# A change to a kernel

A Trainium2 kernel in raw Bass. Each change is traced through the code before it is run; then its result is given, and at the end why.

## The inputs

From the reference program:

~~~python
D_MODEL = 2048
BATCH = 1
SEQ = 256
DEPTH = 1
MIX_WIDTH = D_MODEL
ATT_HEADS = 8
ATT_HEAD_DIM = (MIX_WIDTH // 2) // ATT_HEADS
ATT_WIDTH = ATT_HEADS * ATT_HEAD_DIM
DILATED_CONFIGS = ((128, 1), (512, 4), (2048, 16))
RET_HEADS = 8
RET_V_DIM = (MIX_WIDTH - ATT_WIDTH) // RET_HEADS
RET_K_DIM = RET_V_DIM // 2
RET_QK_WIDTH = RET_HEADS * RET_K_DIM
RET_WIDTH = RET_HEADS * RET_V_DIM
RET_CHUNK = 128
IN_WIDTHS = (ATT_WIDTH, ATT_WIDTH, ATT_WIDTH, RET_QK_WIDTH, RET_QK_WIDTH, RET_WIDTH, RET_WIDTH)
IN_WIDTH = sum(IN_WIDTHS)
IN_SPLITS = tuple(int(i) for i in np.cumsum(IN_WIDTHS)[:-1])
D_FF = ((8 * D_MODEL // 3 + 255) // 256) * 256
N_ADA = 9
EPS = 1e-6
kernel_name = 'hybrid_dilated_attn_retention_macaron_adaln'
_drawn_inputs = setup_inputs
def setup_inputs(seed: int = 0) -> dict:
    key = jax.random.key(seed)
    ks = jax.random.split(key, 16)
    D = D_MODEL
    f32 = jnp.float32
    def nrm(k, shape, scale):
        return jax.random.normal(k, shape, f32) * scale
    def gain(k):
        return 1.0 + 0.01 * jax.random.normal(k, (DEPTH, D), f32)
    return {
        'x': jax.random.normal(ks[0], (BATCH, SEQ, D), f32),
        'c': jax.random.normal(ks[1], (BATCH, D), f32),
        'w_ada': nrm(ks[2], (DEPTH, D, N_ADA * D), 0.5 * D ** -0.5),
        'b_ada': nrm(ks[3], (DEPTH, N_ADA * D), 0.01),
        'g_ffn1': gain(ks[4]),
        'w1_gate': nrm(ks[5], (DEPTH, D, D_FF), D ** -0.5),
        'w1_up': nrm(ks[6], (DEPTH, D, D_FF), D ** -0.5),
        'w1_down': nrm(ks[7], (DEPTH, D_FF, D), D_FF ** -0.5),
        'g_mix': gain(ks[8]),
        'w_in': nrm(ks[9], (DEPTH, D, IN_WIDTH), D ** -0.5),
        'w_out': nrm(ks[10], (DEPTH, MIX_WIDTH, D), MIX_WIDTH ** -0.5),
        'g_ffn2': gain(ks[11]),
        'w2_gate': nrm(ks[12], (DEPTH, D, D_FF), D ** -0.5),
        'w2_up': nrm(ks[13], (DEPTH, D, D_FF), D ** -0.5),
        'w2_down': nrm(ks[14], (DEPTH, D_FF, D), D_FF ** -0.5),
        'g_final': 1.0 + 0.01 * jax.random.normal(ks[15], (D,), f32),
    }
def setup_inputs(seed=0):
    import zlib
    import numpy as np
    out = dict(_drawn_inputs(seed))
    spreads = {}
    factors = {'b_ada': 5.944, 'g_ffn1': 8.0, 'g_mix': 8.0, 'g_ffn2': 8.0, 'g_final': 5.49}
    for name, (base, spread) in spreads.items():
        noise = np.random.default_rng([zlib.crc32(name.encode()), seed]).standard_normal(out[name].shape)
        drawn = base * np.exp(spread * noise) if base else spread * noise
        out[name] = __import__('jax').numpy.asarray(drawn.astype(out[name].dtype))
    for name, factor in factors.items():
        out[name] = (out[name] * factor).astype(out[name].dtype)
    return out
~~~

## The kernel

This version passes the check below. Parts that the changes do not touch are left out, as marked.

~~~python
from contextlib import ExitStack
import numpy as np
import concourse.bass as bass
import concourse.mybir as mybir
F32 = mybir.dt.float32
F32R = mybir.dt.float32r
BF16 = mybir.dt.bfloat16
ALU = mybir.AluOpType
ACT = mybir.ActivationFunctionType
AX = mybir.AxisListType
P = 128
T = 256
D = 2048
DT = D // P
FF = 5632
GW = 512
NT = GW // P
KC = 2
CH = KC * GW
RING = 4
HEADS = 8
DK = 64
MIX_IN = 6144
EPS = 1e-6
ATT_SCALE = 128 ** -0.5
RET_SCALE = DK ** -0.5
NEG = -1.0e30
BODIES = FF // GW
FA = 6
EARLY = 4
LATE = 2
SLICES = DT // KC
SET = 4
GATES = (2, 5, 8)
AQ, AK, AV, RQ, RK, RV, RG = 0, 8, 16, 24, 28, 32, 40
class Group:
    def __init__(self, kind, n, side, chunks, ahead=None, tile0=0, column=0, parted=0, early_side=None):
        self.kind, self.n, self.side, self.chunks, self.count = kind, n, side, list(chunks), len(chunks)
        self.first, self.last = self.chunks[0], self.chunks[-1]
        self.ahead, self.tile0, self.column = ahead, tile0, column
        self.parted, self.early_side = parted, early_side
GATE, UP, DOWN, IN, OUT = "gate", "up", "down", "in", "out"
def early_steps():
    sets = [(8, 9, 10, 11), (4, 5, 6, 7), (0, 1, 2, 3)]
    order = [(0, 0, 0), (0, 1, 0), (1, 0, 0), (0, 1, 1), (1, 1, 0), (1, 0, 1), (1, 1, 1), (1, 0, 2), (1, 1, 2),
             (2, 0, 0), (2, 0, 1), (2, 0, 2), (1, 1, 3), (2, 0, 3), (1, 1, 4), (2, 1, 0), (2, 1, 1), (2, 1, 2), (2, 1, 3)]
    order += [(2, half, s) for s in range(4, SLICES) for half in range(2)]
    return [(g, s) for n, half, s in order for g in sets[n][2 * half:2 * half + 2]]
STEPS = early_steps()
# ... lines 50 to 52 left out
    def add(kind, side, count, first, tile0=0, column=0, early=(), early_side=None):
        g = Group(kind, numbers[kind], side, [*early, *range(first, first + count)], held.get(side), tile0, column,
                  len(early), early_side)
        numbers[kind] += 1
        held[side] = g
        groups.append(g)
# ... lines 59 to 90 left out
GROUPS, MARKS = plan()
WHOLE, PARTED, LATER = GROUPS[:SET], GROUPS[SET:3 * SET], GROUPS[SET:]
ASIDE = sorted(PARTED, key=lambda g: g.chunks[g.parted - 1])
OPEN_END = len(STEPS)
OPEN_W = OPEN_END - 4
CHUNKS = MARKS["end"]
NORM_AT = {1: MARKS["in"] - 1, 2: MARKS["ffn2"] - 1, 3: CHUNKS - 1}
TAIL = 4
QUARTERS = ((0, 0), (0, 1), (1, 0), (1, 1), (0, 2), (1, 2), (0, 3), (1, 3))
UNITS = ((0, 0, 2), (0, 2, 2), (0, 4, 4), (1, 0, 2), (1, 2, 2), (1, 4, 4), (0, 8, 4), (1, 8, 4), (0, 12, 4), (1, 12, 4))
NU = len(UNITS)
FREED = {q: max(i for i, (t, k, _) in enumerate(UNITS) if QUARTERS.index((t, k // 4)) == q - 4) + 1 for q in range(4, 8)}
HEADS_FROM = MARKS["in"] + 35
ROT_AT = (MARKS["in"] + 57, MARKS["in"] + 65)
RET_FROM = MARKS["in"] + 71
ADA_ORDER = ([16 * v + k for s in range(SLICES) for v in (1, 0) for k in (2 * s, 2 * s + 1)]
             + [16 * v + k for v in (2, 4, 3, 5, 7, 6, 8) for k in range(DT)])
ADA_PACE = ((OPEN_W + 2, 0), (MARKS["in"] - 8, 82), (MARKS["in"] + 6, 82), (MARKS["in"] + 33, 91),
            (MARKS["out"], 91), (MARKS["out"] + 20, 96), (MARKS["ffn2"] + 10, 96), (MARKS["ffn2"] + 78, 112))
def ada_chunks():
    at = []
    for (c0, n0), (c1, n1) in zip(ADA_PACE, ADA_PACE[1:]):
        at += [c0 + (c1 - c0) * (i + 1) // (n1 - n0) - 1 for i in range(n1 - n0)]
    return at
ADA_AT = ada_chunks()
ADA_EARLY = SLICES * 4
LOW_UNTIL = PARTED[5].last - 8
ADA_LOW = sum(at <= LOW_UNTIL for at in ADA_AT)
def vector_done(v):
    return ADA_AT[max(i for i, m in enumerate(ADA_ORDER) if m // DT == v) - ADA_EARLY]
def schedule():
    table = {}
    def put(chunk, *stages):
        table.setdefault(chunk, []).extend(stages)
# ... lines 125 to 129 left out
        def units(name, *numbers):
            return [(name, (n, u)) for u in numbers]
# ... lines 132 to 149 left out
    for g in GROUPS:
        e = g.last
        if g.kind == GATE:
            put(e, ("silu", g.n))
        elif g.kind == UP:
            put(e, ("product", g.n))
            turn = e + 2 if g not in WHOLE else OPEN_END + 2 * g.n
            put(turn, ("turn_hid", g.n))
            put(turn + 1, ("hid_lo", g.n))
        elif g.kind == IN:
            put(e, ("in_keep", g.n))
        else:
            n = next((n for n, c in NORM_AT.items() if c - 4 * g.count < e <= c), None)
            if e not in NORM_AT.values():
                put(e, ("residual", res))
                if n is not None:
                    put(e, ("squares", 4 * n + g.column))
                    if n == 3:
                        put(e + 2, ("final_gain", g.column))
                    if g.column == 2:
                        put(e + 2, ("partial", n))
            else:
                boundary(n, res)
            res += 1
    for i, g in enumerate(PARTED):
        put(g.ahead.last + (0 if g.kind == GATE else 2), ("restore", i))
    h0 = HEADS_FROM
    for h in range(HEADS):
        put(h0 + 3 * h, ("turn_qk", h))
        put(h0 + 3 * h + 1, ("scores", h), ("mask", h))
        put(h0 + 3 * h + 2, ("exp", h))
        put(h0 + 3 * h + 3, ("probs", h))
        put(h0 + 3 * h + 4, ("turn_p", h))
        put(h0 + 3 * h + 5, ("attend", h), ("split_att", h))
    for i, c in enumerate(ROT_AT):
        put(c, ("rotate", i))
    for j in range(4):
        put(ROT_AT[1] + 2 + j, ("turn_qk", HEADS + j))
    for h in range(HEADS):
        put(RET_FROM + 2 * h, ("ret_scores", h))
        put(RET_FROM + 2 * h + 1, ("ret_out", h))
        put(RET_FROM + 2 * h + 2, ("stats", h))
    put(RET_FROM + 9, ("std", 0))
    for h in range(4):
        put(RET_FROM + 11 + h, ("norm_o", h))
    put(RET_FROM + 17, ("std", 1), ("silu_g", 0))
    for p in range(2):
        put(RET_FROM + 18 + p, ("gated", 2 * p), ("gated", 2 * p + 1))
        put(RET_FROM + 19 + p, ("turn_y", p))
        put(RET_FROM + 20 + p, ("split_ret", p))
    for h in range(4, 8):
        put(RET_FROM + 17 + h // 2, ("norm_o", h))
    for p in range(2, 4):
        put(RET_FROM + 25, *([("silu_g", 1)] if p == 2 else []), ("gated", 2 * p), ("gated", 2 * p + 1))
        put(RET_FROM + 25 + p, ("turn_y", p))
        put(RET_FROM + 25 + p, ("split_ret", p))
    return table
SCHEDULE = schedule()
def ring():
    extra = {NORM_AT[n] + 1 + i: RING + i for n in (1, 2) for i in range(2)}
    slot, before, user, turn = [], [], {}, 0
    for c in range(CHUNKS):
        if c in extra:
            at = extra[c]
        else:
            at, turn = turn % RING, turn + 1
        slot.append(at)
        before.append(user.get(at))
        user[at] = c
    return slot, before
SLOT, BEFORE = ring()
def opening():
    order = [("ada", 0), ("ada", 1), ("inverse", 0), ("ada", 2), ("ada", 3), ("scale", 0), ("w", 0), ("low", 0)]
# ... lines 223 to 237 left out
OPENING = opening()
def ada_done(c):
    return ADA_EARLY + sum(at <= c for at in ADA_AT)
TABLE = [("ident", P), ("eps", 2), ("cos", T), ("sin", T), ("mask", 3 * P), ("count", 3 * P), ("decay", HEADS * T)]
EARLY_COLS = sum(n for _, n in TABLE[:2])
def tables():
    i = np.arange(P)
    part = {"ident": np.eye(P), "eps": np.full((P, 2), EPS)}
    angle = np.repeat(np.float32(1.0) / (np.float32(10000.0) ** np.linspace(0, 1, DK // 2, dtype=np.float32)), 2)
    at = np.arange(T, dtype=np.float32).reshape(2, P).T[:, :, None]
    theta = (at * angle[i % DK][None, None, :]).astype(np.float32).astype(np.float64)
    sign = np.where(i % 2 == 0, -1.0, 1.0)
    part["cos"], part["sin"] = np.cos(theta).reshape(P, T), (np.sin(theta) * sign).reshape(P, T)
# ... lines 251 to 254 left out
    far = np.arange(T)[None, :] - i[:, None]
    log_g = np.log(1.0 - 2.0 ** (-5.0 - np.arange(HEADS)))
    part["decay"] = np.concatenate(
        [np.where(far >= 0, np.exp(np.maximum(far, 0) * lg) * RET_SCALE, 0.0) for lg in log_g], 1)
    return np.concatenate([part[n] for n, _ in TABLE], 1).astype(np.float32)
def build(nc, x_in, c_in, w_ada, b_ada, gains_in, g_final, w_all, table_in_hbm, out_t):
    with ExitStack() as ctx:
        def sb(name, shape, dt=F32):
            return ctx.enter_context(nc.sbuf_tensor(name, shape, dt))
        def sem(name):
            return ctx.enter_context(nc.semaphore(name))
        gate_hbm = nc.dram_tensor("gate_rows", (3, D), F32).ap()
        HID_BYTES = FA * NT * 2 * T * 4
# ... lines 268 to 274 left out
        raw = sb("w_raw", [P, RING, CH])
        s0 = sb("scratch0", [P, 2 * GW])
        s1 = sb("scratch1", [P, 2 * GW])
        s2 = sb("scratch2", [P, 2 * GW])
        s3 = sb("scratch3", [P, 2 * GW])
        tab = sb("table", [P, table_in_hbm.shape[1]])
        ada = sb("ada", [P, 9 * DT])
# ... lines 282 to 292 left out
        rinv = sb("inverse_root", [P, 2])
        var = sb("var", [P, 3, 2 * HEADS])
        mv = sb("mean_var", [P, 2 * HEADS, 2])
        stats = sb("stats", [P, 2, 6])
        mx = sb("score_max", [P, 2, 2])
        nmx = sb("neg_max", [P, 2, 2])
# ... lines 299 to 305 left out
        hid = nc.alloc_sbuf_tensor_at("hidden", [P, FA * NT, 2 * T], F32R, offset=low)
        proj = nc.alloc_sbuf_tensor_at("projections", [P, MIX_IN // P, T], F32, offset=low)
        proj_r = nc.alloc_sbuf_tensor_at("projections_split", [P, MIX_IN // P, T], F32R, offset=low)
        ada_early = nc.alloc_sbuf_tensor_at("ada_early", [P, EARLY, D], F32, offset=low)
        xnt = nc.alloc_sbuf_tensor_at("x_turned", [P, DT, T], F32, offset=low + EARLY * D * 4)
        ada_low = nc.alloc_sbuf_tensor_at("ada_raw_low", [P, LATE, D], F32, offset=low + EARLY * D * 4)
        ps = ctx.enter_context(nc.psum_tensor("banks", [P, 8, 512], F32))
# ... lines 313 to 317 left out
        mask, count = tb["mask"], tb["count"]
        junk = s0[:, :].bitcast(BF16)
        c_in_sem = sem("c_in")
        ident_in = sem("ident_in")
# ... lines 322 to 330 left out
        early_in = [sem(f"early_in{i}") for i in range(EARLY)]
        ada_in = [sem(f"ada_in{i}") for i in range(LATE)]
        c_ready = sem("c_ready")
        hi_ready = sem("hi_ready")
        lo_ready = sem("lo_ready")
        w_free = sem("w_free")
        ada_step = sem("ada_step")
        gate_ready = sem("gate_ready")
        gate_out = sem("gate_out")
        gate_in = sem("gate_in")
        silu_ready = sem("silu_ready")
        hid_f32 = sem("hid_f32")
        hid_turned = sem("hid_turned")
        hid_hi = sem("hid_hi")
        hid_ready = sem("hid_ready")
        in_kept = sem("in_kept")
        res_free = sem("res_free")
        res_step = sem("res_step")
        sq_ready = sem("sq_ready")
        part_ready = sem("part_ready")
        rinv_ready = sem("rinv_ready")
        half_done = sem("half_done")
        mod_hi = sem("mod_hi")
        gained = sem("gained")
        root_ready = sem("root_ready")
        scl_ready = sem("scl_ready")
        xn_ready = sem("xn_ready")
        xt_done = sem("xt_done")
        xt_kept = sem("xt_kept")
        mod_f32 = sem("mod_f32")
        mod_ready = sem("mod_ready")
        dve_step = sem("dve_step")
        qk_turned = sem("qk_turned")
        qk_kept = sem("qk_kept")
        g_silu = sem("g_silu")
        rot_kept = sem("rot_kept")
        ra_done = sem("ra_done")
        ra_kept = sem("ra_kept")
        ro_done = sem("ro_done")
        ro_kept = sem("ro_kept")
        var_ready = sem("var_ready")
        std_ready = sem("std_ready")
        y_ret = sem("y_ret")
        y_turned = sem("y_turned")
        y_hi = sem("y_hi")
        y_ready = sem("y_ready")
        sc_done = sem("sc_done")
        sc_masked = sem("sc_masked")
        max_ready = sem("max_ready")
        exp_ready = sem("exp_ready")
        p_ready = sem("p_ready")
        pt_done = sem("pt_done")
        pt_kept = sem("pt_kept")
        ao_done = sem("ao_done")
        out_act = sem("out_act")
        out_dve = sem("out_dve")
        out_stored = sem("out_stored")
        block = ctx.enter_context(nc.Block())
        def hid_tiles(b):
            n = b % BODIES
            first = NT * (n if n < FA else n - FA)
            return slice(first, first + NT)
        def hid_buf(b):
            return (s1, s2)[b % 2]
        def by_tile(bank, n):
            return ps[:, bank:bank + (n + 1) // 2, :].rearrange("p b (n t) -> p (b n) t", t=T)
        def aside(i):
            at = i % 2 * 2 * GW
            if i < 4:
                return araw[:, i // 2, at:at + 2 * GW]
            if i < 6:
                return gate_row[:, at:at + 2 * GW]
            return tab[:, EARLY_COLS + at:EARLY_COLS + at + 2 * GW]
        def group(kind, n):
            return next(g for g in GROUPS if g.kind == kind and g.n == n)
        def both(buf):
            return buf.rearrange("p (b n) -> p b n", b=2)
        def scaled(q):
            return (s1, s2)[q % 2]
        def w_parts(c):
            at = SLOT[c]
            return (whi[:, at, :], wlo[:, at, :]) if at < RING else (whx[:, at - RING, :], wlx[:, at - RING, :])
        def unit_count(m):
            return SLICES + NU * (m[0] - 1) + m[1] + 1
        def xn_buf(t, q):
            return scaled(q)[:, t * GW:t * GW + GW]
        def xn_count(n, t, q):
            return 4 + 8 * (n - 1) + QUARTERS.index((t, q)) + 1
        def turned(u):
            t, k, count = UNITS[u]
            return ps[:, 4 + QUARTERS.index((t, k // 4)) % 4, k % 4 * P:(k % 4 + count) * P]
        def plain_unit(u):
            t, k, count = UNITS[u]
            at = 512 * (QUARTERS.index((t, k // 4)) % 2) + k % 4 * P
            return s3[:, at:at + count * P]
        def last_before(n, u):
            quarter = QUARTERS.index((UNITS[u][0], UNITS[u][1] // 4)) - 2
            if quarter < 0:
                return SLICES + NU * (n - 1)
            return SLICES + NU * (n - 1) + max(i for i, (t, k, _) in enumerate(UNITS) if QUARTERS.index((t, k // 4)) == quarter) + 1
        def plain(j):
            return s3[:, 512 * (j % 2):512 * (j % 2) + 512]
        def y_split(k):
            hi, lo = (AQ + k, AK + k) if k < HEADS else (RV + k - HEADS, RG + k - HEADS)
            return proj_r[:, hi, :], proj_r[:, lo, :]
        def y_pair(p):
            return proj_r[:, RV + 2 * p:RV + 2 * p + 2, :], proj_r[:, RG + 2 * p:RG + 2 * p + 2, :]
        def y_bank(p):
            return 6 + p % 2
        def turned_pair(n):
            first, second = (AQ + n, AK + n) if n < HEADS else (RQ + n - HEADS, RK + n - HEADS)
            return proj[:, first:second + 1:second - first, :]
        def att_buf(s, h):
            return s[:, (h % 2) * 512:(h % 2) * 512 + 3 * P]
        RES_GROUPS = [g for g in GROUPS if g.kind in (DOWN, OUT)]
        IN_GROUPS = [g for g in GROUPS if g.kind == IN]
        @block.sync
        def _(sp):
            def w_chunk(c):
                if c >= RING:
                    sp.wait_ge(lo_ready, c - RING + 1)
                sp.dma_start(raw[:, c % RING, :], w_all[c]).then_inc(raw_in[c % RING], 16)
            def early_tile(i):
                if i >= EARLY:
                    sp.wait_ge(ada_step, i - EARLY + 1)
                sp.dma_start(ada_early[:, i % EARLY, :], w_ada[i]).then_inc(early_in[i % EARLY], 16)
            def late_tile(i):
                if i - ADA_EARLY >= LATE:
                    sp.wait_ge(ada_step, i - LATE + 1)
                else:
                    sp.wait_ge(mod_f32, SLICES)
                if i < ADA_EARLY + ADA_LOW:
                    place = ada_low
                else:
                    sp.wait_ge(restored, 4)
                    place = araw
                sp.dma_start(place[:, i % LATE, :], w_ada[i]).then_inc(ada_in[i % LATE], 16)
            def gate_store(layer):
                sp.wait_ge(gate_ready, layer + 1)
                sp.dma_start(gate_hbm[layer].rearrange("(p j) -> p j", j=DT), gate_col[:, :]).then_inc(gate_out, 16)
            def gate_load(layer):
                sp.wait_ge(gate_out, 16 * layer + 16)
                if layer == 0:
                    sp.wait_ge(restored, 6)
                else:
                    sp.wait_ge(res_free, (8, 12)[layer - 1])
                sp.dma_start(gate_row[:, :], gate_hbm[layer:layer + 1].to_broadcast([P, D])).then_inc(gate_in, 16)
            sp.dma_start(c_col[:, :], c_in).then_inc(c_in_sem, 16)
            sp.dma_start(tab[:, 0:EARLY_COLS], table_in_hbm[:, 0:EARLY_COLS]).then_inc(ident_in, 16)
# ... lines 480 to 527 left out
        def _(act):
            def w_hi(c):
                act.wait_ge(raw_in[c % RING], 16 * (c // RING + 1))
                if BEFORE[c] is not None:
                    act.wait_ge(w_free, BEFORE[c] + 1)
                if SLOT[c] >= RING:
                    act.wait_ge(ada_step, ada_done(c))
                nc.scalar.copy(w_parts(c)[0], raw[:, c % RING, :]).then_inc(hi_ready, 1)
            def set_group_aside(g):
                act.wait_ge(w_free, g.chunks[g.parted - 1] + 1)
                nc.scalar.copy(both(aside(PARTED.index(g))), ps[:, 2 * g.early_side:2 * g.early_side + 2, :]).then_inc(set_aside, 1)
            def restore(i):
                g = PARTED[i]
                act.wait_ge(set_aside, len(PARTED))
                if g.kind == GATE:
                    act.wait_ge(silu_ready, g.ahead.n + 1)
                else:
                    act.wait_ge(hid_f32, g.ahead.n + 1)
                nc.scalar.copy(ps[:, 2 * g.side:2 * g.side + 2, :], both(aside(i))).then_inc(restored, 1)
            def silu(b):
                g = group(GATE, b)
                act.wait_ge(w_free, g.last + 1)
                if b >= 2:
                    act.wait_ge(hid_turned, b - 1)
                nc.scalar.activation(both(hid_buf(b)[:, :]), ps[:, 2 * g.side:2 * g.side + 2, :], ACT.Silu).then_inc(silu_ready, 1)
            def hid_high(b):
                act.wait_ge(hid_turned, b + 1)
                if b == 0:
                    act.wait_ge(ada_step, ADA_EARLY)
                elif b == 4:
                    act.wait_ge(ada_step, ADA_EARLY + ADA_LOW)
                nc.scalar.copy(hid[:, hid_tiles(b), 0:T], by_tile(4, NT)).then_inc(hid_hi, 1)
            def in_keep(i):
                g = IN_GROUPS[i]
                act.wait_ge(w_free, g.last + 1)
                for t in range(2):
                    ins = nc.scalar.copy(proj[:, g.tile0:g.tile0 + NT, t * P:t * P + P],
                                         ps[:, 2 * g.side + t, :].rearrange("p (n i) -> p n i", i=P))
                ins.then_inc(in_kept, 1)
            def squares(m):
                n, q = m // 4, m % 4
                act.wait_ge(sq_ready, 5 * n - 3 + q)
                for t in range(2):
                    act.wait_ge(res_step, 2 * (RES_AT[n] + q) + t + 1)
                    ins = nc.scalar.activation(s3[:, t * GW:t * GW + GW], xs[:, t, GW * q:GW * q + GW], ACT.Square,
                                               accum_out=ssq[:, t, q:q + 1])
                ins.then_inc(sq_ready, 1)
            def tail_squares(m):
                n, t = m // 2, m % 2
                act.wait_ge(res_step, 2 * (RES_AT[n] + 3) + t + 1)
                nc.scalar.activation(s2[:, t * GW:t * GW + GW], xs[:, t, 3 * GW:], ACT.Square,
                                     accum_out=ssq[:, t, 3:4]).then_inc(sq_ready, 1)
            def warm_root(n):
                nc.scalar.activation(warm[:, n:n + 1], eps[:, 0:1], ACT.Sqrt)
            def take_root(m):
                n, t = m // 2, m % 2
                act.wait_ge(part_ready, n)
                act.wait_ge(sq_ready, 5 * n - 3 + 3 + t + 1)
                nc.scalar.activation(root[:, t:t + 1], ssq[:, t, 3:4], ACT.Sqrt, bias=part[:, t:t + 1],
                                     scale=1.0 / D).then_inc(root_ready, 1)
            def normed_first(q):
                if q >= 2:
                    act.wait_ge(xt_done, 2 * (q - 2) + 2)
                for t in range(2):
                    ins = nc.scalar.activation(xn_buf(t, q), xs[:, t, GW * q:GW * q + GW], ACT.Copy, scale=rinv[:, t:t + 1])
                ins.then_inc(xn_ready, 1)
            def keep_x(j):
                act.wait_ge(xt_done, j + 1)
                nc.scalar.copy(xnt[:, 2 * j:2 * j + 2, :], by_tile(j, 2)).then_inc(xt_kept, 1)
            def modulate_first(j):
                act.wait_ge(const_in, 32)
                act.wait_ge(scl_ready, j + 1)
                act.wait_ge(xt_kept, j + 1)
                if j >= 2:
                    act.wait_ge(mod_ready, j - 1)
                for t, k in enumerate((2 * j, 2 * j + 1)):
                    ins = nc.scalar.activation(plain(j)[:, t * T:t * T + T], xnt[:, k, :], ACT.Identity, scale=scl[:, k:k + 1],
                                               bias=ada[:, k:k + 1])
                ins.then_inc(mod_f32, 1)
                if j < 2:
                    return
                act.wait_ge(mod_f32, j + 1)
                nc.scalar.copy(xsp[:, 2 * j:2 * j + 2, 0:T], plain(j).rearrange("p (n t) -> p n t", t=T)).then_inc(mod_hi, 1)
            def modulate(m):
                n, u = m
                t, k0, tiles = UNITS[u]
                act.wait_ge(scl_ready, SLICES + n)
                act.wait_ge(xt_done, unit_count((n, max(i for i, (half, k, _) in enumerate(UNITS) if (half, k // 4) == (t, k0 // 4)))))
                act.wait_ge(mod_ready, last_before(n, u))
                for i in range(tiles):
                    k = k0 + i
                    ins = nc.scalar.activation(plain_unit(u)[:, i * P:i * P + P], turned(u)[:, i * P:i * P + P], ACT.Identity,
                                               scale=scl[:, k:k + 1], bias=ada[:, 3 * n * DT + k:3 * n * DT + k + 1])
                ins.then_inc(mod_f32, 1)
            def final(t):
                act.wait_ge(rinv_ready, 6 + t)
                act.wait_ge(gained, 2)
                nc.scalar.activation(xs[:, t, 0:2 * GW], xs[:, t, 0:2 * GW], ACT.Copy, scale=rinv[:, t:t + 1]).then_inc(out_act, 1)
            def keep_qk(n):
                act.wait_ge(qk_turned, n + 1)
                nc.scalar.copy(turned_pair(n), ps[:, 7, :].rearrange("p (n t) -> p n t", t=T)).then_inc(qk_kept, 1)
            def exp(h):
                act.wait_ge(max_ready, h + 1)
                e = att_buf(s0, h)
                nc.scalar.activation(e[:, 0:P], e[:, 0:P], ACT.Exp, bias=nmx[:, h % 2, 0:1])
                nc.scalar.activation(e[:, P:3 * P], e[:, P:3 * P], ACT.Exp, bias=nmx[:, h % 2, 1:2]).then_inc(exp_ready, 1)
            def keep_p(h):
                act.wait_ge(pt_done, h + 1)
                if h >= 2:
                    act.wait_ge(ao_done, h - 1)
                nc.scalar.copy(att_buf(s1, h), ps[:, 5, 0:3 * P]).then_inc(pt_kept, 1)
            def att_hi(h):
                act.wait_ge(ao_done, h + 1)
                nc.scalar.copy(y_split(h)[0], ps[:, 6, 0:T]).then_inc(y_hi, 1)
            def keep_o(h):
                act.wait_ge(ro_done, h + 1)
                nc.scalar.copy(proj[:, RV + h, :], ps[:, 5, 0:T]).then_inc(ro_kept, 1)
            def std(half):
                act.wait_ge(var_ready, half + 1)
                c = slice(HEADS * half, HEADS * half + HEADS)
                nc.scalar.activation(var[:, 2, c], var[:, 1, c], ACT.Sqrt).then_inc(std_ready, 1)
            def silu_g(half):
                act.wait_ge(in_kept, len(IN_GROUPS) - 1 + half)
                g = proj[:, RG + 4 * half:RG + 4 * half + 4, :]
                nc.scalar.activation(g, g, ACT.Silu).then_inc(g_silu, 1)
            def ret_hi(p):
                act.wait_ge(y_turned, p + 1)
                nc.scalar.copy(y_pair(p)[0], by_tile(y_bank(p), 2)).then_inc(y_hi, 1)
            stage = {"silu": silu, "restore": restore, "turn_hid": hid_high, "in_keep": in_keep, "squares": squares, "root": take_root,
                     "tail_squares": tail_squares, "warm_root": warm_root, "final": final, "mod": modulate, "turn_qk": keep_qk, "exp": exp, "turn_p": keep_p, "split_att": att_hi,
                     "ret_out": keep_o, "std": std, "silu_g": silu_g, "split_ret": ret_hi}
            act.wait_ge(c_in_sem, 16)
            nc.scalar.activation(c_col[:, :], c_col[:, :], ACT.Silu).then_inc(c_col_ready, 1)
            act.wait_ge(ident_in, 16)
            warm_root(0)
            act.wait_ge(c_turned, 1)
            nc.scalar.copy(c_row[:, 0:D // 2], ps[:, 4:6, :].rearrange("p b n -> p (b n)")).then_inc(c_ready, 1)
            for t in range(2):
                act.wait_ge(x_in_sem[t], 16)
# ... lines 667 to 707 left out
        def _(dve):
            steps = [0]
            def then(ins):
                steps[0] += 1
                ins.then_inc(dve_step, 1)
                dve.wait_ge(dve_step, steps[0])
            def w_lo(c):
                dve.wait_ge(hi_ready, c + 1)
                hi, lo = w_parts(c)
                nc.vector.tensor_tensor(lo, raw[:, c % RING, :], hi.bitcast(F32), ALU.subtract).then_inc(lo_ready, 1)
# ... lines 718 to 729 left out
            def set_gate(layer):
                v = GATES[layer]
                dve.wait_ge(ada_step, max(i for i, m in enumerate(ADA_ORDER) if m // DT == v) + 1)
                if layer > 0:
                    dve.wait_ge(gate_out, 16 * layer)
                nc.vector.tensor_scalar(gate_col[:, :], ada[:, v * DT:v * DT + DT], (0.5, 1.0, 0.5)[layer], None,
                                        ALU.mult).then_inc(gate_ready, 1)
            def mod_scale(n, tiles=slice(0, DT), done=None):
                v = 3 * n + 1
                dve.wait_ge(ada_step, max(i for i, m in enumerate(ADA_ORDER) if m // DT in (v, v - 1)) + 1 if n else done)
                nc.vector.scalar_tensor_tensor(out=scl[:, tiles], in0=ada[:, v * DT + tiles.start:v * DT + tiles.stop], scalar=1.0,
                                               in1=gain[:, n, tiles], op0=ALU.add, op1=ALU.mult).then_inc(scl_ready, 1)
            def product(b):
                g, gate = group(UP, b), hid_buf(b)[:, :]
                dve.wait_ge(w_free, g.last + 1)
                dve.wait_ge(silu_ready, b + 1)
                nc.vector.tensor_tensor(both(gate), both(gate), ps[:, 2 * g.side:2 * g.side + 2, :], ALU.mult).then_inc(hid_f32, 1)
            def hid_low(b):
                dve.wait_ge(hid_hi, b + 1)
                tiles = hid_tiles(b)
                nc.vector.tensor_tensor(hid[:, tiles, T:2 * T], by_tile(4, NT), hid[:, tiles, 0:T].bitcast(F32),
                                        ALU.subtract).then_inc(hid_ready, 1)
            def residual(r):
                g = RES_GROUPS[r]
                cols = slice(GW * g.column, GW * g.column + GW)
                dve.wait_ge(w_free, g.last + 1)
                dve.wait_ge(gate_in, 16 * (1 if r < 8 else 2 if r < 12 else 3))
# ... lines 757 to 766 left out
            def tail_residual(m):
                r, t = m // 2, m % 2
                g = RES_GROUPS[r]
                cols = slice(GW * g.column, GW * g.column + GW)
                if t == 0:
                    dve.wait_ge(half_done, TAIL_NUMBER[r])
# ... lines 773 to 783 left out
            def partial(n):
                dve.wait_ge(sq_ready, 5 * n)
                then(nc.vector.tensor_reduce(total[:, :], ssq[:, :, 0:3], AX.X, ALU.add))
                nc.vector.tensor_scalar(part[:, :], total[:, :], 1.0 / D, EPS, ALU.mult, ALU.add).then_inc(part_ready, 1)
            def inverse(m):
                n, t = m // 2, m % 2
                dve.wait_ge(root_ready, 2 * n + t)
                ins = nc.vector.reciprocal(rinv[:, t:t + 1], root[:, t:t + 1])
                ins.then_inc(rinv_ready, 1)
                dve.wait_ge(rinv_ready, 2 * n + t)
            def final_gain(q):
                dve.wait_ge(sq_ready, 5 * 3 - 3 + q + 1)
                dve.wait_ge(final_in, 16)
                cols = slice(GW * q, GW * q + GW)
                for t in range(2):
                    ins = nc.vector.tensor_tensor(xs[:, t, cols], xs[:, t, cols], c_row[:, cols], ALU.mult)
                ins.then_inc(gained, 1)
            def final(t):
                if t == 0:
                    dve.wait_ge(gained, 3)
                x = xs[:, t, 3 * GW:]
                nc.vector.scalar_tensor_tensor(out=x, in0=x, scalar=rinv[:, t:t + 1], in1=c_row[:, 3 * GW:],
                                               op0=ALU.mult, op1=ALU.mult)
                x = xs[:, t, 2 * GW:3 * GW]
                nc.vector.tensor_scalar(x, x, rinv[:, t:t + 1], None, ALU.mult).then_inc(out_dve, 1)
            def normed(m):
                n, (t, q) = m[0], QUARTERS[m[1]]
                if q >= 2:
                    last = max(u for u, (half, k, _) in enumerate(UNITS) if half == t and k // 4 == q - 2)
                    dve.wait_ge(xt_done, unit_count((n, last)))
                nc.vector.tensor_scalar(xn_buf(t, q), xs[:, t, GW * q:GW * q + GW], rinv[:, t:t + 1], None,
                                        ALU.mult).then_inc(xn_ready, 1)
            def low_first(j):
                pair = xsp[:, 2 * j:2 * j + 2, :]
                if j < 2:
                    dve.wait_ge(mod_f32, j + 1)
                    then(nc.vector.tensor_copy(pair[:, :, 0:T], plain(j).rearrange("p (n t) -> p n t", t=T)))
                else:
                    dve.wait_ge(mod_hi, j - 1)
                nc.vector.tensor_tensor(pair[:, :, T:2 * T], plain(j).rearrange("p (n t) -> p n t", t=T),
                                        pair[:, :, 0:T].bitcast(F32), ALU.subtract).then_inc(mod_ready, 1)
            def split_x(m):
                t, k, tiles = UNITS[m[1]]
                y = plain_unit(m[1]).rearrange("p (n t) -> p n t", t=P)
                hi = xsp[:, k:k + tiles, t * P:t * P + P]
                lo = xsp[:, k:k + tiles, T + t * P:T + t * P + P]
                dve.wait_ge(mod_f32, unit_count(m))
                then(nc.vector.tensor_copy(hi, y))
                nc.vector.tensor_tensor(lo, y, hi.bitcast(F32), ALU.subtract).then_inc(mod_ready, 1)
            def mask_scores(h):
# ... lines 834 to 836 left out
                else:
                    dve.wait_ge(ada_step, ada_done(HEADS_FROM + 1))
                e = att_buf(s0, h)
                nc.vector.scalar_tensor_tensor(out=e, in0=ps[:, 4, 0:3 * P], scalar=ATT_SCALE, in1=mask,
                                               op0=ALU.mult, op1=ALU.add).then_inc(sc_masked, 1)
                dve.wait_ge(sc_masked, h + 1)
                nc.vector.tensor_reduce(mx[:, h % 2, 0:1], e[:, 0:P], AX.X, ALU.max)
                then(nc.vector.tensor_reduce(mx[:, h % 2, 1:2], e[:, P:3 * P], AX.X, ALU.max))
                nc.vector.tensor_scalar(nmx[:, h % 2, :], mx[:, h % 2, :], -1.0, None, ALU.mult).then_inc(max_ready, 1)
            def probs(h):
                dve.wait_ge(exp_ready, h + 1)
                e = att_buf(s0, h)
                cuts = (slice(0, P), slice(P, 3 * P))
                for b, cut in enumerate(cuts):
                    ins = nc.vector.tensor_tensor_reduce(e[:, cut], e[:, cut], count[:, cut], 1.0, 0.0, ALU.mult,
                                                         ALU.add, den[:, h % 2, b:b + 1])
                then(ins)
                then(nc.vector.reciprocal(rden[:, h % 2, :], den[:, h % 2, :]))
                for b, cut in enumerate(cuts):
                    ins = nc.vector.tensor_scalar(e[:, cut], e[:, cut], rden[:, h % 2, b:b + 1], None, ALU.mult)
                ins.then_inc(p_ready, 1)
            def att_lo(h):
                dve.wait_ge(y_hi, h + 1)
                hi, lo = y_split(h)
                nc.vector.tensor_tensor(lo, ps[:, 6, 0:T], hi.bitcast(F32), ALU.subtract).then_inc(y_ready, 1)
            def rotated(i):
                dve.wait_ge(in_kept, RQ // NT + i + 1)
                if i > 0:
                    dve.wait_ge(rot_kept, i)
                x = proj[:, RQ + 4 * i:RQ + 4 * i + 4, :]
                u = s3[:, :].rearrange("p (n t) -> p n t", t=T)
                v = s2[:, :].rearrange("p (n t) -> p n t", t=T)
                def everywhere(table):
                    return table.unsqueeze(1).to_broadcast([P, 4, table.shape[1]])
                nc.vector.tensor_tensor(u, x, everywhere(cos), ALU.mult)
                nc.vector.tensor_tensor(v[:, :, 0:T:2], x[:, :, 1:T:2], everywhere(sin[:, 0:T:2]), ALU.mult)
                then(nc.vector.tensor_tensor(v[:, :, 1:T:2], x[:, :, 0:T:2], everywhere(sin[:, 1:T:2]), ALU.mult))
                nc.vector.tensor_tensor(x, u, v, ALU.add).then_inc(rot_kept, 1)
            def decayed(h):
                dve.wait_ge(ra_done, h + 1)
                if h >= 2:
                    dve.wait_ge(ro_done, h - 1)
                a, dec = att_buf(s2, h), tb["decay"][:, h * T:h * T + T]
                nc.vector.tensor_tensor(a[:, 0:T], ps[:, 4, 0:T], dec, ALU.mult)
                nc.vector.tensor_tensor(a[:, T:T + P], ps[:, 4, T:T + P], dec[:, 0:P], ALU.mult).then_inc(ra_kept, 1)
            def head_stats(h):
                dve.wait_ge(ro_kept, h + 1)
                nc.vector.bn_stats(stats[:, 0, :], proj[:, RV + h, 0:P])
                then(nc.vector.bn_stats(stats[:, 1, :], proj[:, RV + h, P:T]))
                nc.vector.bn_aggr(mv[:, 2 * h, :], stats[:, 0, :])
                then(nc.vector.bn_aggr(mv[:, 2 * h + 1, :], stats[:, 1, :]))
            def inverse_var(half):
                c = slice(HEADS * half, HEADS * half + HEADS)
                then(nc.vector.tensor_scalar(var[:, 0, c], mv[:, c, 1], EPS, None, ALU.add))
                nc.vector.reciprocal(var[:, 1, c], var[:, 0, c]).then_inc(var_ready, 1)
            def norm_o(h):
                dve.wait_ge(std_ready, h // 4 + 1)
                for t in range(2):
                    o, m = proj[:, RV + h, t * P:t * P + P], 2 * h + t
                    ins = nc.vector.tensor_scalar(o, o, mv[:, m, 0:1], var[:, 2, m:m + 1], ALU.subtract, ALU.mult)
                then(ins)
            def gated(h):
                dve.wait_ge(g_silu, h // 4 + 1)
                g = proj[:, RG + h, :]
                nc.vector.tensor_tensor(g, proj[:, RV + h, :], g, ALU.mult).then_inc(y_ret, 1)
            def ret_lo(p):
                dve.wait_ge(y_hi, HEADS + p + 1)
                hi, lo = y_pair(p)
                nc.vector.tensor_tensor(lo, by_tile(y_bank(p), 2), hi.bitcast(F32), ALU.subtract).then_inc(y_ready, 1)
            stage = {"ada": ada_tile, "gate_col": set_gate, "mod_scale": mod_scale, "product": product, "hid_lo": hid_low,
                     "residual": residual, "tail_residual": tail_residual, "partial": partial, "inverse": inverse,
                     "final_gain": final_gain, "final": final, "xn": normed, "split_x": split_x, "mask": mask_scores,
                     "probs": probs, "split_att": att_lo, "rotate": rotated, "ret_scores": decayed, "stats": head_stats,
                     "std": inverse_var, "norm_o": norm_o, "gated": gated, "split_ret": ret_lo}
            dve.wait_ge(c_turned, 2)
            nc.vector.tensor_copy(c_row[:, D // 2:], ps[:, 6:8, :].rearrange("p b n -> p (b n)")).then_inc(c_ready, 1)
            dve.wait_ge(c_ready, 2)
            dve.wait_ge(const_in, 32)
            for kind, n in OPENING:
                if kind == "ada":
                    ada_tile(n)
                elif kind == "inverse":
                    dve.wait_ge(root_ready, 1)
                    nc.vector.reciprocal(rinv[:, :], root[:, :]).then_inc(rinv_ready, 1)
                elif kind == "w":
                    w_lo(n)
                elif kind == "scale":
                    mod_scale(0, slice(2 * n, 2 * n + 2), 4 * n + 4)
                else:
                    low_first(n)
            for c in range(OPEN_W - RING, CHUNKS):
                for name, n in SCHEDULE.get(c, ()):
                    if name in stage:
                        stage[name](n)
                if c + RING < CHUNKS:
                    w_lo(c + RING)
        @block.tensor
        def _(pe):
            def product_chunk(c, x, k0, bank, first, last, tokens=(0, 1)):
                whole, rest = w_parts(c)
                for k in range(k0, k0 + KC):
                    at = (k - k0) * GW
                    hi, lo = whole[:, at:at + GW], rest[:, at:at + GW]
                    for t in tokens:
                        x_hi, x_lo = x(k, t)
                        o = ps[:, bank + t, :]
                        nc.tensor.matmul(o, x_hi, hi, start=(first and k == k0), stop=False, skip_group_check=True)
                        nc.tensor.matmul(o, x_hi, lo, start=False, stop=False, skip_group_check=True)
                        ins = nc.tensor.matmul(o, x_lo, hi, start=False, stop=(last and k == k0 + KC - 1), skip_group_check=True)
# ... lines 946 to 948 left out
            def halves(x):
                return lambda k, t: (x[:, k, t * P:t * P + P], x[:, k, T + t * P:T + t * P + P])
            def mixed(k, t):
                hi, lo = y_split(k)
                return hi[:, t * P:t * P + P], lo[:, t * P:t * P + P]
            def banks_free(g):
                if g.kind == GATE:
                    pe.wait_ge(silu_ready, g.n + 1)
                elif g.kind == UP:
                    pe.wait_ge(hid_f32, g.n + 1)
                elif g.kind == IN:
                    pe.wait_ge(in_kept, g.n + 1)
                else:
                    pe.wait_ge(res_free, RES_GROUPS.index(g) + 1)
            def turn_hid(b):
                pe.wait_ge(hid_f32, b + 1)
                if b == 0:
                    pe.wait_ge(silu_ready, 2)
                else:
                    pe.wait_ge(hid_ready, b)
                h, turned = hid_buf(b), by_tile(4, NT)
                for n in range(NT):
                    for t in range(2):
                        ins = nc.tensor.transpose(turned[:, n, t * P:t * P + P], h[:, t * GW + n * P:t * GW + n * P + P], ident)
                ins.then_inc(hid_turned, 1)
            def turn_x(j):
                pe.wait_ge(xn_ready, j // 2 + 1)
                x = scaled(j // 2)
                for k in (2 * j, 2 * j + 1):
                    for t in range(2):
                        ins = nc.tensor.transpose(ps[:, j, k % 2 * T + t * P:k % 2 * T + t * P + P],
                                                  x[:, t * GW + k % 4 * P:t * GW + k % 4 * P + P], ident)
                ins.then_inc(xt_done, 1)
            def turn_unit(n, u):
                t, k, tiles = UNITS[u]
                quarter = QUARTERS.index((t, k // 4))
                pe.wait_ge(xn_ready, xn_count(n, t, k // 4))
                if quarter >= 4:
                    pe.wait_ge(mod_f32, SLICES + NU * (n - 1) + FREED[quarter])
                x = xn_buf(t, k // 4)
                for i in range(tiles):
                    at = (k % 4 + i) * P
                    ins = nc.tensor.transpose(turned(u)[:, i * P:i * P + P], x[:, at:at + P], ident)
                ins.then_inc(xt_done, 1)
            def turn_qk(n):
                if n < HEADS:
                    pe.wait_ge(in_kept, AK // NT + n // NT + 1)
                else:
                    pe.wait_ge(rot_kept, 2)
                if n >= 1:
                    pe.wait_ge(qk_kept, n)
                pair = turned_pair(n)
                for i in range(2):
                    for t in range(2):
                        ins = nc.tensor.transpose(ps[:, 7, i * T + t * P:i * T + t * P + P], pair[:, i, t * P:t * P + P], ident)
                ins.then_inc(qk_turned, 1)
            def scores(h):
                if h == 0:
                    pe.wait_ge(table_in, 16)
                else:
                    pe.wait_ge(sc_masked, h)
                pe.wait_ge(qk_kept, h + 1)
                q, k = proj[:, AQ + h, :], proj[:, AK + h, :]
                nc.tensor.matmul(ps[:, 4, 0:P], q[:, 0:P], k[:, 0:P], start=True, stop=True)
                nc.tensor.matmul(ps[:, 4, P:3 * P], q[:, P:T], k, start=True, stop=True).then_inc(sc_done, 1)
            def turn_p(h):
                pe.wait_ge(p_ready, h + 1)
                if h >= 1:
                    pe.wait_ge(pt_kept, h)
                e = att_buf(s0, h)
                for b in range(3):
                    ins = nc.tensor.transpose(ps[:, 5, b * P:b * P + P], e[:, b * P:b * P + P], ident)
                ins.then_inc(pt_done, 1)
            def attend(h):
                pe.wait_ge(pt_kept, h + 1)
                pe.wait_ge(in_kept, AV // NT + h // NT + 1)
                if h >= 1:
                    pe.wait_ge(y_ready, h)
                pt, v = att_buf(s1, h), proj[:, AV + h, :]
                nc.tensor.matmul(ps[:, 6, 0:T], v[:, 0:P], pt[:, 0:T], start=True, stop=False, skip_group_check=True)
                nc.tensor.matmul(ps[:, 6, P:T], v[:, P:T], pt[:, T:T + P], start=False, stop=True,
                                 skip_group_check=True).then_inc(ao_done, 1)
            def ret_scores(h):
                pe.wait_ge(qk_kept, HEADS + h // 2 + 1)
                if h == 0:
                    pe.wait_ge(sc_masked, HEADS)
                else:
                    pe.wait_ge(ra_kept, h)
                rows = slice(DK * (h % 2), DK * (h % 2) + DK)
                q, k = proj[rows, RQ + h // 2, :], proj[rows, RK + h // 2, :]
                nc.tensor.matmul(ps[:, 4, 0:T], k[:, 0:P], q, start=True, stop=True)
                nc.tensor.matmul(ps[:, 4, T:T + P], k[:, P:T], q[:, P:T], start=True, stop=True).then_inc(ra_done, 1)
            def ret_out(h):
                pe.wait_ge(ra_kept, h + 1)
                pe.wait_ge(in_kept, RV // NT + h // NT + 1)
                if h == 0:
                    pe.wait_ge(pt_kept, HEADS)
                else:
                    pe.wait_ge(ro_kept, h)
                a, v = att_buf(s2, h), proj[:, RV + h, :]
                nc.tensor.matmul(ps[:, 5, 0:P], a[:, 0:P], v[:, 0:P], start=True, stop=True)
                nc.tensor.matmul(ps[:, 5, P:T], a[:, P:T], v[:, 0:P], start=True, stop=False)
                nc.tensor.matmul(ps[:, 5, P:T], a[:, T:T + P], v[:, P:T], start=False, stop=True).then_inc(ro_done, 1)
            def turn_y(p):
                pe.wait_ge(y_ret, 2 * p + 2)
                if p == 0:
                    pe.wait_ge(y_ready, HEADS)
                elif p == 1:
                    pe.wait_ge(qk_kept, HEADS + 4)
                else:
                    pe.wait_ge(y_ready, HEADS + p - 1)
                for i in range(2):
                    for t in range(2):
                        ins = nc.tensor.transpose(by_tile(y_bank(p), 2)[:, i, t * P:t * P + P],
                                                  proj[:, RG + 2 * p + i, t * P:t * P + P], ident)
                ins.then_inc(y_turned, 1)
            stage = {"turn_hid": turn_hid, "turn_qk": turn_qk, "scores": scores, "turn_p": turn_p,
                     "attend": attend, "ret_scores": ret_scores, "ret_out": ret_out, "turn_y": turn_y}
            def operand(g, i):
                if g in WHOLE or g in PARTED:
                    pe.wait_ge(mod_ready, i + 1)
                elif g.kind == DOWN:
                    if g.column == 0 and i % 2 == 0:
                        before = RES_GROUPS.index(g) // 4
                        done = (0, FA, None, BODIES, BODIES + FA)[before]
                        pe.wait_ge(hid_ready, done + i // 2 + 1)
                    return halves(hid)
                elif g.kind == OUT:
                    if g.column == 0:
                        pe.wait_ge(y_ready, 2 * i + 2 if i < 4 else HEADS + i - 3)
                    return mixed
                return halves(xsp)
# ... lines 1081 to 1148 left out
RES_AT = {1: 4, 2: 8, 3: 16}
TAIL_NUMBER = {7: 1, 11: 2, 19: 3}
def chunks(w):
    k, n = w.shape
    return w.reshape(k // (KC * P), KC, P, n // GW, GW).transpose(3, 0, 2, 1, 4).reshape(n // GW, k // (KC * P), P, CH)
def columns(v):
    return np.ascontiguousarray(v.reshape(-1, P).T)
# ... lines 1156 to 1171 left out
def ada_in_order(w):
    w = w.T.reshape(9, D, D)
    tiles = [w[v].reshape(P, DT, D).transpose(1, 0, 2) if v in GATES else w[v].reshape(DT, P, D) for v in range(9)]
    return np.ascontiguousarray(np.concatenate(tiles, 0)[ADA_ORDER])
def ada_columns(b):
    b = b.reshape(9, D)
    return np.ascontiguousarray(np.concatenate(
        [b[v].reshape(P, DT) if v in GATES else columns(b[v]) for v in range(9)], 1))
def kernel(x, c, w_ada, b_ada, g_ffn1, w1_gate, w1_up, w1_down, g_mix, w_in, w_out,
# ... lines 1181 to 1195 left out
    args = [nc.dram_tensor(name, a.shape, F32, kind="ExternalInput").ap() for name, a in arrays.items()]
    out = nc.dram_tensor("out_t", (P, 2, D), F32, kind="ExternalOutput").ap()
# ... lines 1198 to 1202 left out
~~~

## The check

Each version is built for the chip and then run in the instruction-level simulator with its race detector on. The run must end, and the outputs must be finite and agree with the reference within bounds. A version can fail by a data race, a semaphore race, a deadlock, NaN or inf, wrong values, a read of memory that it has not written, or a refusal by the build. The simulator fills memory that was never written with NaN and refuses most reads of bytes that still belong to an earlier tile.

## Change 1, to the kernel above

~~~diff
--- before.py
+++ after.py
@@ -183,6 +183,7 @@
         put(h0 + 3 * h + 5, ("attend", h), ("split_att", h))
     for i, c in enumerate(ROT_AT):
         put(c, ("rotate", i))
+    put(ROT_AT[1], ("clear", 0), ("clear", 1))
     for j in range(4):
         put(ROT_AT[1] + 2 + j, ("turn_qk", HEADS + j))
     for h in range(HEADS):
@@ -364,6 +365,7 @@
         qk_kept = sem("qk_kept")
         g_silu = sem("g_silu")
         rot_kept = sem("rot_kept")
+        cleared = sem("cleared")
         ra_done = sem("ra_done")
         ra_kept = sem("ra_kept")
         ro_done = sem("ro_done")
@@ -440,6 +442,9 @@
         def turned_pair(n):
             first, second = (AQ + n, AK + n) if n < HEADS else (RQ + n - HEADS, RK + n - HEADS)
             return proj[:, first:second + 1:second - first, :]
+        def alone(p):
+            buf = (s3, s0)[p // 2].rearrange("p (n h t) -> p n h t", n=2, h=2)
+            return buf[:, p % 2, :, :]
         def att_buf(s, h):
             return s[:, (h % 2) * 512:(h % 2) * 512 + 3 * P]
         RES_GROUPS = [g for g in GROUPS if g.kind in (DOWN, OUT)]
@@ -625,6 +630,14 @@
                 nc.scalar.activation(xs[:, t, 0:2 * GW], xs[:, t, 0:2 * GW], ACT.Copy, scale=rinv[:, t:t + 1]).then_inc(out_act, 1)
             def keep_qk(n):
                 act.wait_ge(qk_turned, n + 1)
+                if n >= HEADS:
+                    act.wait_ge(cleared, 2)
+                    q = ps[:, 7, 0:T]
+                    for i in range(2):
+                        rows = slice(DK * i, DK * i + DK)
+                        nc.scalar.copy(alone(n - HEADS)[rows, i, :], q[rows, :])
+                    nc.scalar.copy(proj[:, RK + n - HEADS, :], ps[:, 7, T:2 * T]).then_inc(qk_kept, 1)
+                    return
                 nc.scalar.copy(turned_pair(n), ps[:, 7, :].rearrange("p (n t) -> p n t", t=T)).then_inc(qk_kept, 1)
             def exp(h):
                 act.wait_ge(max_ready, h + 1)
@@ -872,6 +885,14 @@
                 nc.vector.tensor_tensor(v[:, :, 0:T:2], x[:, :, 1:T:2], everywhere(sin[:, 0:T:2]), ALU.mult)
                 then(nc.vector.tensor_tensor(v[:, :, 1:T:2], x[:, :, 0:T:2], everywhere(sin[:, 1:T:2]), ALU.mult))
                 nc.vector.tensor_tensor(x, u, v, ALU.add).then_inc(rot_kept, 1)
+            def clear(buf):
+                if buf == 1:
+                    dve.wait_ge(y_ready, HEADS)
+                for p in range(2 * buf, 2 * buf + 2):
+                    for i in range(2):
+                        rows = slice(DK * (1 - i), DK * (1 - i) + DK)
+                        ins = nc.vector.memset(alone(p)[rows, i, :], 0.0)
+                ins.then_inc(cleared, 1)
             def decayed(h):
                 dve.wait_ge(ra_done, h + 1)
                 if h >= 2:
@@ -906,7 +927,7 @@
             stage = {"ada": ada_tile, "gate_col": set_gate, "mod_scale": mod_scale, "product": product, "hid_lo": hid_low,
                      "residual": residual, "tail_residual": tail_residual, "partial": partial, "inverse": inverse,
                      "final_gain": final_gain, "final": final, "xn": normed, "split_x": split_x, "mask": mask_scores,
-                     "probs": probs, "split_att": att_lo, "rotate": rotated, "ret_scores": decayed, "stats": head_stats,
+                     "probs": probs, "split_att": att_lo, "rotate": rotated, "clear": clear, "ret_scores": decayed, "stats": head_stats,
                      "std": inverse_var, "norm_o": norm_o, "gated": gated, "split_ret": ret_lo}
             dve.wait_ge(c_turned, 2)
             nc.vector.tensor_copy(c_row[:, D // 2:], ps[:, 6:8, :].rearrange("p b n -> p (b n)")).then_inc(c_ready, 1)
@@ -1034,8 +1055,7 @@
                     pe.wait_ge(sc_masked, HEADS)
                 else:
                     pe.wait_ge(ra_kept, h)
-                rows = slice(DK * (h % 2), DK * (h % 2) + DK)
-                q, k = proj[rows, RQ + h // 2, :], proj[rows, RK + h // 2, :]
+                q, k = alone(h // 2)[:, h % 2, :], proj[:, RK + h // 2, :]
                 nc.tensor.matmul(ps[:, 4, 0:T], k[:, 0:P], q, start=True, stop=True)
                 nc.tensor.matmul(ps[:, 4, T:T + P], k[:, P:T], q[:, P:T], start=True, stop=True).then_inc(ra_done, 1)
             def ret_out(h):
~~~

### Trace

1. The diff, hunk by hunk.
- `schedule`: `clear 0` and `clear 1` are put at chunk ROT_AT[1] = in+65, after `("rotate", 1)` in that chunk's list.
- `cleared`: one new semaphore.
- `alone(p)`: views s3 (p = 0, 1) or s0 (p = 2, 3), each [128, 1024], as n=2, h=2, t=256; it gives [128, 2, 256].
- `keep_qk(n)`, n = 8..11: waits `cleared` 2, writes two half-partition copies of PSUM bank 7 columns 0:256 into `alone(n-8)`, and copies columns 256:512 into `proj[:, RK+n-8]`. RQ is no longer written back.
- `clear(buf)`: four DVE memsets to 0.0 on s3 or s0.
- Stage table: "clear" is added for DVE only.
- `ret_scores(h)`: q comes from `alone(h//2)[:, h%2, :]`, k is all 128 partitions of `proj[:, RK+h//2]`.

2. Arithmetic. For h=0, the old matmul contracted rows 0:64 of RQ+0 and RK+0. The new q is `alone(0)[:, 0, :]`. `keep_qk(8)` with i=0 writes rows 0:64 of index 0, and i=1 writes rows 64:128 of index 1. `clear(0)` with p=0, i=0 has `rows = slice(DK * (1 - i), ...)` = 64:128 of index 0, and i=1 gives 0:64 of index 1. Index 0 therefore holds head 0 above zeros, and index 1 holds zeros above head 1. Middle h=3: `alone(1)[:, 1, :]`, s3 columns 768:1024, data in rows 64:128. Last h=7: `alone(3)[:, 1, :]`, s0 columns 768:1024. The extra 64 rows of k meet exact zeros; those k values are transposed projections copied by `nc.scalar.copy(proj[:, RK + n - HEADS, :]...)`, finite. The sum is unchanged.

3. Coverage and shape. Are all bytes read by the PE written? Each [128, 256] slice is half memset and half copied, with no gap. The memsets take 64 partitions from 0 or 64, fp32 into SBUF. The copies read PSUM as fp32 at partition 0 or 64 and write the same partitions. Both matmul operands are now fp32 with 128 partitions starting at 0, and the output is still `ps[:, 4, 0:T]` and `T:T+P`, 384 fp32 in one bank. `proj` and the scratch buffers are all F32. Legal.

4. View construction. `(s3, s0)[p // 2].rearrange(...)` is called on the tensor itself, where `rotated` writes `s3[:, :].rearrange`. No printed line shows whether the object from `nc.sbuf_tensor` accepts it; this stays a small builder risk and cannot decide the verdict.

5. Is s0 free at `clear(1)`? Its last users are head 7 of attention: DVE probs, ACT exp, PE `turn_p(7)`, at in+35+21+4 = in+60. `dve.wait_ge(y_ready, HEADS)` needs 8. `att_lo(7)` at in+61 gives the eighth after `y_hi` 8, which needs `ao_done` 8, which needs `pe.wait_ge(pt_kept, 8)`, hence `pt_done` 8 and the finished reads of s0. The chain reaches back through p_ready and exp_ready too. Only `att_lo` and `ret_lo` raise `y_ready`, both on DVE; ret_lo comes later. Every conflicting s0 access is ordered.

6. Does the ada work's `junk = s0...` land on `alone(2)` or `alone(3)`? `ada_tile` is left out, but `ADA_PACE` holds 91 from in+33 to `MARKS["out"]`, so no tile is scheduled there. The next five spread over out..out+20, the first at out+3. With 12 IN groups of 8 chunks, out lies near in+96, while `ret_scores(7)` is at in+85. DVE must pass `decayed(7)`, `dve.wait_ge(ra_done, 8)`, before that tile, so the PE reads are over. The copies precede those reads through `qk_kept` 12.

7. Is s3 free for `clear(0)`? On DVE the neighbour before it is `rotated(1)`:
`nc.vector.tensor_tensor(x, u, v, ALU.add).then_inc(rot_kept, 1)`
where u is all of s3. `clear(0)` has no wait and memsets s3 next. The write of u is complete: the `then(...)` on the third operation waits on a later increment of the same queue, and the passing add already relies on that for its own read. What remains is a write after a read on one engine. The Trainium skill's VectorE page says the next op does not start until the 8-stage pipe empties, and its warning there concerns a reader seeing stale data after a write. A memset starting after the add has consumed u cannot alter what was read. Does quadrant or an early start spoil this? ScalarE/VectorE queues are described as strict FIFO, yet the skill also says that an op which is not held may start earlier. The add streams u in order while the first memset targets columns 0:256, which the add took first. The hazard is harmless in values, but the existing `if i > 0: dve.wait_ge(rot_kept, i)` shows that reuse of u and v was guarded before. Whether the race detector counts a same-queue read-then-write is not shown, so this place stays open.

8. s3 against the other engines. ACT copies into s3 wait `qk_turned` 9, which follows `pe.wait_ge(rot_kept, 2)`, so the add is done before any ACT write, and `cleared` 2 covers the memsets. Later users: `squares` of norm 2 writes s3 only after `res_step` from OUT residuals. Those follow `w_free` from PE chunks issued after `ret_scores(7)`, and OUT's operands need `y_ready` from the retention results. Earlier modulate writes were already followed by `rotated(0)`, which overwrote s3. Ordered.

9. PE visibility. `ret_scores(h)` waits `qk_kept` HEADS+h//2+1: 9 for h=0, 10 for h=3, 12 for h=7. The increment sits on the last of three ACT copies, as in passing pairs such as `decayed`, where only the last of two operations increments. ACT waited `cleared` 2 first, so the zeros reach the PE transitively. `cleared` is raised once per clear by DVE and waited only at its final value 2; no other increment can meet it.

10. Bank 7. `turn_qk(n)` waits `qk_kept` n, raised after the third copy, so both 256-column halves are read before the next transposes. `turn_y(1)` still waits `qk_kept` HEADS+4 = 12.

11. Progress. DVE meets `clear` at in+65; `y_ready` 8 came from its own in+61 stage. ACT meets `keep_qk(8)` at in+67 and depends on DVE's in+65 work, which depends on `in_kept` 8 as `rotated(1)` already did. PE's `turn_qk(8)` at in+67 needs `rot_kept` 2 alone. No cycle appears.

12. Lost write-back of RQ: tiles 24..27 are read afterwards by nobody. `y_split` uses AQ, AK, RV and RG, and `ret_scores` no longer reads RQ.

13. Weighing. No certain fault was found. The riskiest new access is the first memset of `clear(0)` directly behind the add that reads s3; in-order execution on the Vector queue closes it for values. The s0 half is closed by `dve.wait_ge(y_ready, HEADS)`. The forecast is a pass; if it fails, a race report on s3 is the likeliest form.

Verdict before the run: it passes the check (chance of passing: 77 in 100).

### Result

The version failed with a data race.

~~~text
RaceCondition: Single-core race (core 0)
WRITE(scratch3) without proper synchronization with prior op READ(scratch3) which is DVE instruction #792, but this WRITE is only synchronized with DVE instructions through #791.
Prior Instruction I-5806 : DVE TensorTensor wait:S[dve_step]>=40 out=[dt.float32@projections_53_set+7168:[[12288, 128], [1, 1024]]] in=[dt.float32@scratch3_set:[[1024, 128], [1, 1024]], dt.float32@scratch2_set:[[1024, 128], [1, 1024]]] op=AluOpType.add  update:S[rot_kept]++1
Current Instruction I-5807 : DVE Memset out=[dt.float32@scratch3_set+65536:[[1024, 64], [1, 256]]] mode=Const constant=0 
~~~

## Trying a fix

Step 7 names the place. READ(scratch3), #792 (I-5806), is the add of `rotated(1)`; the WRITE is `clear(0)`'s first memset (I-5807). Synchronization ends at #791, which `then(...)` awaited. Queue order does not replace waiting for `rot_kept` 2, the add's own increment.

~~~diff
--- before.py
+++ after.py
@@ -887,4 +887,5 @@
                 nc.vector.tensor_tensor(x, u, v, ALU.add).then_inc(rot_kept, 1)
             def clear(buf):
+                dve.wait_ge(rot_kept, 2)
                 if buf == 1:
                     dve.wait_ge(y_ready, HEADS)
~~~

`rot_kept` reaches 2 only when the add of `rotated(1)` is complete, so the memsets of s3 follow its read. That stage precedes `clear` in the same chunk's list, so the wait cannot block; for `clear(1)` it is already met. No count changes. The s0 half keeps its `y_ready` wait. The remaining risk is a second fault that this one hid, likely around the left-out `ada_tile` or in the half-partition copies, and it weighs little. Chance of passing: 90 in 100.

The patched version passed the check.

The pass confirms that the wait on `rot_kept` closes the s3 race and that no other fault that the check finds was hidden behind it. It leaves open the behaviour on a chip, where the patched version was not run. The order is real, so the patch cures the fault. The line also runs in `clear(1)`, where it is already met and adds nothing. No part of the change is given up, and the s0 half has its own wait.

## Why change 1 failed

The rule, taken from the message, is that a Vector write over bytes that an earlier Vector instruction reads needs an explicit drain between the two or a wait that covers that instruction: on its own increment, on that of a later compute instruction of the same queue, or on another engine's increment that follows one of these. `decayed(0)` is of the last kind: it writes s2, which the same add reads, after a wait on `ra_done`, and the PE raises `ra_done` only after a chain that begins with `rot_kept` 2. In the passing kernel `dve.wait_ge(rot_kept, i)` protects `u` between the two `rotated` calls, and no Vector write of s3 directly follows `rotated(1)`.

On a chip. The Trainium skill's model of held Vector instructions points to no harm. The memset's output starts in quadrant 2, the add's in quadrant 0, so the memset is held until the add has finished. That is the skill's model; it was not run on a chip.

The trace in hindsight. Step 7 found the exact pair and noted that `clear(0)` "has no wait", then argued only about values: "The hazard is harmless in values". It left the detector's view open, and step 13 nevertheless closed the place with "in-order execution on the Vector queue closes it for values". The check names a data race as a failure in itself, so harmless values could not settle it.

The code showed the convention. Step 7 quoted `if i > 0: dve.wait_ge(rot_kept, i)`, a Vector wait on the Vector engine's own add, and saw that reuse was guarded before, but did not conclude that `clear(0)` needs the same guard.

Step 7 also raised the quadrant question without working it out. The deciding points of steps 5, 6 and 9 hold. Step 11 is wrong that `turn_qk(8)` needs `rot_kept` 2 "alone": the code also has `pe.wait_ge(qk_kept, n)`, here 8. The eighth increment comes from `keep_qk(7)`, which does not wait on `cleared`, so no cycle follows.

To carry over. When a new instruction overwrites a scratch buffer that the instruction before it on the same Vector queue reads, look for an explicit drain between the two, or a wait on that reader's own increment, on that of a later compute instruction of that queue, or on another engine's increment that is ordered after one of these. An argument that the values come out right does not answer the race detector.
